# A change to a kernel

A Trainium2 kernel in raw Bass. Each change is traced through the code before it is run; then its result is given, and at the end why.

## The inputs

From the reference program:

~~~python
D_MODEL = 1024
BATCH = 1
SEQ = 1024
DEPTH = 1
DEC_BATCH = 1
DEC_SEQ = 32
PAST_LEN = 2048
CHUNK = 64
HEAD_DIM = 64
N_HEADS_DN = 8
N_HEADS_SB = 8
DN_WIDTH = N_HEADS_DN * HEAD_DIM
SB_WIDTH = N_HEADS_SB * HEAD_DIM
MIX_WIDTH = DN_WIDTH + SB_WIDTH
CONV_K = 4
CONV_DIM = 3 * DN_WIDTH
D_FF = 4 * D_MODEL
PLE_DIM = 256
SB_QBLOCK = 128
SB_SCALE = HEAD_DIM ** -0.5
NORM_EPS = 1e-6
SB_OFFSET = CONV_DIM + DN_WIDTH + 2 * N_HEADS_DN
IN_SPLITS = (CONV_DIM, CONV_DIM + DN_WIDTH, CONV_DIM + DN_WIDTH + N_HEADS_DN, SB_OFFSET,
             SB_OFFSET + SB_WIDTH, SB_OFFSET + 2 * SB_WIDTH)
IN_DIM = SB_OFFSET + 3 * SB_WIDTH
kernel_name = "hybrid_deltanet_stickbreak_stream_step"
_drawn_inputs = setup_inputs
def setup_inputs(seed: int = 0) -> dict:
    key = jax.random.key(seed)
    ks = jax.random.split(key, 32)
    f32 = jnp.float32
    def nrm(k, shape, scale):
        return jax.random.normal(k, shape, f32) * scale
    def gain(k, shape):
        return 1.0 + 0.05 * jax.random.normal(k, shape, f32)
    dt = jnp.exp(jax.random.uniform(ks[20], (DEPTH, N_HEADS_DN), f32, math.log(1e-3), math.log(1e-1)))
    return {
        "x_prompt": nrm(ks[0], (BATCH, SEQ, D_MODEL), 1.0),
        "x_sample": nrm(ks[1], (DEC_BATCH, DEC_SEQ, D_MODEL), 1.0),
        "cache_conv": nrm(ks[2], (DEPTH, DEC_BATCH, CONV_K - 1, CONV_DIM), 1.0),
        "state_delta": nrm(ks[3], (DEPTH, DEC_BATCH, N_HEADS_DN, HEAD_DIM, HEAD_DIM), 0.3),
        "cache_k": nrm(ks[4], (DEPTH, DEC_BATCH, PAST_LEN, N_HEADS_SB, HEAD_DIM), 1.0),
        "cache_v": nrm(ks[5], (DEPTH, DEC_BATCH, PAST_LEN, N_HEADS_SB, HEAD_DIM), 1.0),
        "p_prompt": nrm(ks[6], (DEPTH, BATCH, SEQ, PLE_DIM), 1.0),
        "p_sample": nrm(ks[7], (DEPTH, DEC_BATCH, DEC_SEQ, PLE_DIM), 1.0),
        "g_mix": gain(ks[8], (DEPTH, D_MODEL)),
        "w_in": nrm(ks[9], (DEPTH, D_MODEL, IN_DIM), D_MODEL ** -0.5),
        "conv_w": nrm(ks[10], (DEPTH, CONV_K, CONV_DIM), CONV_K ** -0.5),
        "a_log": jnp.log(jax.random.uniform(ks[11], (DEPTH, N_HEADS_DN), f32, 1.0, 16.0)),
        "dt_bias": dt + jnp.log(-jnp.expm1(-dt)),
        "g_out_dn": gain(ks[12], (DEPTH, HEAD_DIM)),
        "g_q_sb": gain(ks[13], (DEPTH, HEAD_DIM)),
        "g_k_sb": gain(ks[14], (DEPTH, HEAD_DIM)),
        "w_out": nrm(ks[15], (DEPTH, MIX_WIDTH, D_MODEL), MIX_WIDTH ** -0.5),
        "g_mlp": gain(ks[16], (DEPTH, D_MODEL)),
        "w_up": nrm(ks[17], (DEPTH, D_MODEL, D_FF), D_MODEL ** -0.5),
        "w_down": nrm(ks[18], (DEPTH, D_FF, D_MODEL), D_FF ** -0.5),
        "g_ple": gain(ks[19], (DEPTH, D_MODEL)),
        "w_ple_gate": nrm(ks[21], (DEPTH, D_MODEL, D_MODEL), D_MODEL ** -0.5),
        "w_ple_proj": nrm(ks[22], (DEPTH, PLE_DIM, D_MODEL), PLE_DIM ** -0.5),
    }
def setup_inputs(seed=0):
    import zlib
    import numpy as np
    out = dict(_drawn_inputs(seed))
    spreads = {}
    factors = {'g_out_dn': 3.507, 'g_q_sb': 5.949, 'g_ple': 29.689}
    for name, (base, spread) in spreads.items():
        noise = np.random.default_rng([zlib.crc32(name.encode()), seed]).standard_normal(out[name].shape)
        drawn = base * np.exp(spread * noise) if base else spread * noise
        out[name] = jnp.asarray(drawn.astype(out[name].dtype))
    for name, factor in factors.items():
        out[name] = (out[name] * factor).astype(out[name].dtype)
    return out
~~~

## The kernel

This version passes the check below. Parts that the changes do not touch are left out, as marked.

~~~python
from contextlib import ExitStack
import concourse.bass as bass
from concourse import mybir
F32 = mybir.dt.float32
F32R = mybir.dt.float32r
ALU = mybir.AluOpType
ACT = mybir.ActivationFunctionType
AX = mybir.AxisListType
P = 128
EPS = 1e-6
class Chain:
    def __init__(self, eng, sem):
        self.eng, self.sem, self.count, self.offset = eng, sem, 0, 0
# ... lines 14 to 17 left out
    def wait(self):
        self.eng.wait_ge(self.sem, self.count + self.offset)
    def link(self, instruction):
        self.mark(instruction)
        self.wait()
    def enter(self, i, per):
        self.start, self.per, self.offset = self.count, per, i * per
    def leave(self, trips):
        assert self.count - self.start == self.per, (self.count - self.start, self.per)
        self.count = self.start + self.per * trips
        self.offset = 0
def trunk_step(nc, x_prompt, x_sample, cache_conv, state_delta, cache_k, cache_v, p_prompt, p_sample, g_mix,
# ... lines 30 to 33 left out
    TP, TS = x_prompt.shape[1], x_sample.shape[1]
    T = TP + TS
    H, HD = a_log.shape[1], g_out_dn.shape[1]
    W = H * HD
# ... lines 38 to 41 left out
    KT = D // P
    NT = TP // P
    CH = T // 3
    WT = W // P
# ... lines 46 to 48 left out
    tile_rows = [P] * NT + [TS]
    NTT = len(tile_rows)
# ... lines 51 to 68 left out
    with ExitStack() as ctx:
        def sb(name, shape, dt=F32):
            return ctx.enter_context(nc.sbuf_tensor(name, shape, dt))
        def sem(name):
            return ctx.enter_context(nc.semaphore(name))
        act_hi = sb("act_hi", [P, KT, T], F32R)
        act_lo = sb("act_lo", [P, KT, T], F32R)
# ... lines 76 to 78 left out
        ident = sb("ident", [P, P])
        ones = sb("ones", [P, P])
        halves = sb("halves", [P, P])
        tri = sb("tri", [P, P])
        tri8 = sb("tri8", [P, P])
        neg_strict = sb("neg_strict", [P, P])
# ... lines 85 to 91 stand in the diff
        gates = sb("gates", [P, NTT, 2 * H])
        glog = sb("glog", [P, NTT, H])
        beta = sb("beta", [P, NTT, H])
        small = sb("small", [P, 64])
        heads_g = sb("heads_g", [P, 3, HD])
        dn_par = sb("dn_par", [P, 2, H])
        AW = 11776
        area = sb("area", [P, AW])
# ... lines 100 to 103 left out
        psum = ctx.enter_context(nc.psum_tensor("psum", [P, 8, 512], F32))
        def bank(b):
            return psum[:, b, :]
# ... lines 107 to 114 left out
        ab_split = sem("ab_split")
# ... lines 116 to 135 left out
        v_stored = sem("v_stored")
        z_silu = sem("z_silu")
# ... lines 138 to 143 stand in the diff
        dense_free = sem("dense_free")
        added = sem("added")
# ... lines 146 to 154 left out
        q_staged = sem("q_staged")
# ... lines 156 to 177 left out
        so_split = sem("so_split")
        c_loaded = sem("c_loaded")
        z_loaded = sem("z_loaded")
        gu_made = sem("gu_made")
        gc_ready = sem("gc_ready")
        eg_made = sem("eg_made")
# ... lines 184 to 189 stand in the diff
        sd2_made = sem("sd2_made")
        cn_made = sem("cn_made")
# ... lines 192 to 200 left out
        at_made = sem("at_made")
        qt_made = sem("qt_made")
        qg_made = sem("qg_made")
        m_ready = sem("m_ready")
        m_made = sem("m_made")
        t_ready = sem("t_ready")
        x_ready = sem("x_ready")
        t_made = sem("t_made")
        x_made = sem("x_made")
# ... lines 210 to 244 left out
        def carve(base, at, *shape):
            n = 1
            for d in shape:
                n *= d
            flat = base[:, at:at + n]
            if len(shape) == 1:
                return flat
            names = "abcd"[:len(shape)]
            return flat.rearrange(f"p ({' '.join(names)}) -> p {' '.join(names)}",
                                  **dict(zip(names, shape)))
# ... lines 255 to 262 left out
        tok0 = NTT * W
# ... lines 264 to 266 left out
        qk_buf = carve(area, tok0 + W, 2, HC)
        z_buf = carve(area, tok0 + 3 * W, 2, HC)
        XB = T + 6
        YB = T + 3
# ... lines 271 to 276 stand in the diff
        sp_e = carve(area, tok0 + 2 * NTT * H, NTT, H)
        tails_out = carve(area, tok0 + 4 * NTT * H, P)[0:72, :]
        ab_raw = sb("ab_raw", [P, KT, 2 * H])
        ab_hi = sb("ab_hi", [P, KT, 2 * H], F32R)
        ab_lo = sb("ab_lo", [P, KT, 2 * H], F32R)
# ... lines 282 to 300 left out
        d_gu = carve(area, 2560, H, P)
# ... lines 302 to 304 left out
        d_m = carve(area, 6144, H, P)
        d_t = carve(area, 7168, H, P)
        d_x = carve(area2, 2048, 2, H, P)
        d_at = carve(area, 8192, 2, H, P)
# ... lines 309 to 322 left out
        def place_of(h):
            return 4 * (h % 2) + h // 2
# ... lines 325 to 328 left out
        def value_banks(n):
            return psum[0:n, 6:8, 0:4 * HD].rearrange("p u (k d) -> p u k d", k=WT)
        def head_banks(b, rows, n):
            return psum[0:rows, b:b + 2, :].rearrange("p a (h t) -> p (a h) t", h=4)[:, :, 0:n]
# ... lines 333 to 339 stand in the diff
            return 2 * (LEVELS - 2) * c + 2 * (l - 1) + g + 1
        h_t = carve(area, 0, KT, T)
        wide = carve(area, KT * T, 3, T)
        xr_in = carve(area2, 0, 3, D)
        sg_buf = carve(area, KT * T, 2, 512)
        y_buf = carve(area, KT * T + 1024, 2, 512)
# ... lines 346 to 359 left out
        UNITS = 2 * NT
# ... lines 361 to 364 left out
        def _(sp):
# ... lines 366 to 375 left out
            for t, rows in enumerate(tile_rows):
# ... lines 377 to 379 left out
                if t == 2:
                    sp.dma_start(ab_raw[:], win[:, :, CD + W:SBCOL]).then_inc(ab_loaded, 16)
# ... lines 382 to 473 left out
        def _(pool):
# ... lines 475 to 485 left out
            own.wait()
            def keep(m, op, base, pattern, mult, fill=0.0):
                own.mark(pool.affine_select(out=m, in_=m, compare_op=op, fill=fill, base=base,
                                            pattern=pattern, channel_multiplier=mult))
            keep(ident[:], ALU.not_equal, 0, [[-1, P]], 1, 1.0)
            keep(tri[:], ALU.is_ge, 0, [[1, P]], -1)
            keep(tri8[:], ALU.is_ge, 0, [[1, P]], -1)
            keep(neg_strict[:], ALU.is_gt, 0, [[1, P]], -1)
            keep(below[:], ALU.is_gt, 0, [[-1, P]], 1)
# ... lines 495 to 501 stand in the diff
                keep(v, ALU.is_ge, -b, [[-2 * b, P // (2 * b)], [0, 2 * b]], 1)
                own.wait()
                keep(v, ALU.is_gt, 2 * b, [[2 * b, P // (2 * b)], [0, 2 * b]], -1)
                own.wait()
                keep(v, ALU.is_gt, b, [[0, P // (2 * b)], [-1, 2 * b]], 0)
            for j in range(4):
                own.wait()
                rows = below_s[TS * j:TS * (j + 1), 0, :]
                keep(rows, ALU.is_gt, 0, [[-1, TS]], 1)
            own.wait()
            own.mark(pool.tensor_scalar(below_s[:, 1, :], below_s[:, 0, :], -1.0, 1.0, ALU.mult, ALU.add))
            own.wait()
# ... lines 514 to 517 left out
            pool.tensor_tensor(ab_lo[:], ab_raw[:], ab_hi[:].bitcast(F32), ALU.subtract).then_inc(ab_split, 1)
            def split(turn, slot, used, count, hi=None, lo=None):
                hi = w_hi[:, slot, :] if hi is None else hi
                lo = w_lo[:, slot, :] if lo is None else lo
# ... lines 522 to 525 left out
                own.wait()
# ... lines 527 to 548 left out
            own.wait()
            pool.sem_inc(s_staged, 1)
            with pool.Fori(0, WT) as i:
                for j in range(UNITS):
                    u, t = j % 2, j // 2
                    pool.wait_ge(scores_ready, 1 + earlier(i, j, 2))
                    pool.wait_ge(q_staged, 1 + UNITS * i + j)
# ... lines 556 to 562 stand in the diff
                pool.wait_ge(dt_made, c + 1)
                own.link(tt(at, dt, b, ALU.mult))
                tt(at, at, neg_strict[0:n, 0:n].unsqueeze(1).to_broadcast([n, H, n]), ALU.mult).then_inc(dts_made, 1)
                pool.wait_ge(dts_made, c + 1)
                tt(qt, dt, tri8[0:n, 0:n].unsqueeze(1).to_broadcast([n, H, n]), ALU.mult).then_inc(dtq_made, 1)
                pool.wait_ge(dtq_made, c + 1)
                pool.wait_ge(cn_made, c + 1)
                eg = d_eg.rearrange("p (u k) t -> p u k t", u=2)
# ... lines 571 to 576 stand in the diff
                    s = NT % 2
                    pool.wait_ge(s_loaded, 16)
                el = d_el[:, s, :].rearrange("p (u k) -> p u k", u=2).unsqueeze(3)
# ... lines 580 to 595 stand in the diff
                own.enter(i, 4)
                for u in range(2):
                    split(i + 8, u, dense_ready, 4 * i + 2 * u + 10)
                own.leave(2)
# ... lines 600 to 610 left out
        def _(act):
# ... lines 612 to 615 left out
            act.activation(params[:], bank(7)[:, 0:100], ACT.Copy).then_inc(par_done, 1)
# ... lines 617 to 624 left out
            for t, rows in enumerate(tile_rows):
# ... lines 626 to 628 left out
                act.activation(act_hi[:, :, P * t:P * t + rows], token_banks(2 * (t % 2), rows),
                               ACT.Copy).then_inc(x_hi, 1)
            def place(y):
# ... lines 632 to 634 left out
                act.activation((q_t, k_t)[part][:, HT * h:HT * (h + 1), P * t:P * t + rows],
                               bank(2 + y % 2)[:, 0:HC].rearrange("p (k t) -> p k t", k=HT)[:, :, 0:rows],
                               ACT.Copy).then_inc(qk_placed, 1)
# ... lines 638 to 658 left out
            for y in range(2 * HALF, 3 * HALF):
                t, rows, c = y % NTT, tile_rows[y % NTT], HC * (y // NTT % 2)
                act.wait_ge(tok_ready, y + 1)
                act.activation(v_tok[0:rows, t, c:c + HC], bank(y % 2)[0:rows, 0:HC], ACT.Copy).then_inc(tok_free, 1)
# ... lines 663 to 665 left out
            for n in range(HALF):
# ... lines 667 to 671 left out
                act.wait_ge(z_made, n + 1)
                act.sem_inc(tok_free, 1)
# ... lines 674 to 679 stand in the diff
                for u in range(2):
                    own.mark(act.activation(into[:, 0:NT, a, u, :], both[:, 0:NT, a, :, u], ACT.Copy))
                    own.mark(act.activation(into[0:TS, NT, a, u, :], both[0:TS, NT, a, :, u], ACT.Copy))
            own.wait()
# ... lines 684 to 689 left out
            with act.Fori(0, 3) as i:
                own.enter(i, 8)
                for j in range(4):
                    m = 4 * i + j
                    act.wait_ge(dense_ready, m + 1)
                    own.wait()
# ... lines 696 to 703 left out
                    act.activation(x3[:, TP + 3:TP + 6].unsqueeze(2), hist[:, :, bass.ds(m, 1)], ACT.Copy).then_inc(xb_ready, 1)
# ... lines 705 to 712 left out
                    act.dma_start(dst[:, TP:T], cb[:, 0, TP + 3:T + 3]).then_inc(cs_stored, 16)
                own.leave(3)
            own.wait()
            act.sem_inc(tails_made, 1)
            act.wait_ge(tails_t, 1)
            act.activation(tails_out, bank(7)[0:72, 0:P], ACT.Copy).then_inc(tails_c, 1)
# ... lines 719 to 751 left out
            for g in range(2):
# ... lines 753 to 762 left out
                for n in range(5):
                    act.wait_ge(s_turned, 5 * g + n + 1)
                    rows, w = (P, 512) if n < 4 else (TS, P)
                    act.activation(at_buf[0:rows, n % 2, 0:w], bank(4 + n % 2)[0:rows, 0:w],
                                   ACT.Copy).then_inc(s_placed, 1)
                act.wait_ge(so_ready, g + 1)
                act.activation(o_buf[:, g, 0:HD], bank(7)[:, 0:HD], ACT.Copy).then_inc(so_copied, 1)
            act.wait_ge(so_split, 2)
            def prepare(c, s, n, first=False):
# ... lines 772 to 780 left out
                act.activation(d_el[:, s, :].unsqueeze(2), d_eg[:, :, n - 1:n], ACT.Copy).then_inc(el_made, 1)
# ... lines 782 to 789 left out
                act.activation(d_v[0:n, s, :], bank(7)[0:n, :], ACT.Copy).then_inc(kv_placed, 1)
            def output(c, n):
# ... lines 792 to 795 left out
                act.activation(small[0:n, 8:16], small[0:n, 0:8], ACT.Sqrt, scale=1.0 / HD,
                               bias=eps[0:n, :]).then_inc(osd_made, 1)
# ... lines 798 to 811 stand in the diff
            for t, rows in enumerate(tile_rows):
                act.wait_ge(xr_turned, t + 1)
                act.activation(h_t[:, :, P * t:P * t + rows], token_banks(2 * (t % 2), rows),
                               ACT.Copy).then_inc(h_placed, 1)
            def norm_squares(n, tiles):
# ... lines 817 to 824 left out
                for k in range(KT):
                    act.wait_ge(ntmp, KT * n + k + 1)
                    act.activation(act_hi[:, k, :], wide[:, k % 2, :], ACT.Copy).then_inc(nhi, 1)
# ... lines 828 to 839 left out
            for t, rows in enumerate(tile_rows):
                act.wait_ge(p_turned, t + 1)
                act.activation(hid_hi[:, 0:2, P * t:P * t + rows],
                               bank(6 + t % 2)[:, 0:256].rearrange("p (k t) -> p k t", k=2)[:, :, 0:rows],
                               ACT.Copy).then_inc(p_hi, 1)
# ... lines 845 to 851 left out
        def _(dve):
# ... lines 853 to 909 left out
            with dve.Fori(0, 3) as i:
                own.enter(i, 12)
                for j in range(4):
# ... lines 913 to 917 left out
                    for tap in range(4):
# ... lines 919 to 924 left out
                        else:
                            dve.scalar_tensor_tensor(out=yb, in0=x3[:, tap:tap + YB], scalar=w, in1=yb,
                                                     op0=ALU.mult, op1=ALU.add).then_inc(y_ready, 1)
# ... lines 928 to 937 left out
            with dve.Fori(0, WT) as i:
                own.enter(i, 3 * UNITS + 2 * NT)
                for j in range(UNITS):
                    u, w = j % 2, P * (j // 2 + 1)
                    keep, sig = keep_buf[:, u, :], sig_buf[:, u, :]
                    dve.wait_ge(sig_made, 1 + UNITS * i + j + 1)
# ... lines 944 to 947 left out
                    dve.tensor_tensor(sig[:, 0:w - 1], sig[:, 0:w - 1], keep[:, 1:w], ALU.mult).then_inc(att_made, 1)
# ... lines 949 to 953 left out
            for g in range(2):
# ... lines 955 to 959 left out
                dve.tensor_tensor(sig_s[:, 0:SW - 1], sig_s[:, 0:SW - 1], keep_s[:, 1:SW],
                                  ALU.mult).then_inc(s_att, 1)
                dve.wait_ge(so_turned, g + 1)
                src = psum[:, 5:7, 64:64 + TS]
                dst = act_hi[:, WT + 2 * g:WT + 2 * g + 2, TP:T]
                own.link(dve.tensor_copy(dst, src))
                dve.tensor_tensor(act_lo[:, WT + 2 * g:WT + 2 * g + 2, TP:T], src, dst.bitcast(F32),
# ... lines 967 to 976 stand in the diff
                   ALU.subtract).then_inc(t0_made, 1)
            def unit_norms(c, n):
# ... lines 979 to 981 left out
                tt(d_cn[:, :, 0:n], d_c[:, 0:KT, 0:n], rs, ALU.mult).then_inc(cn_made, 1)
            def decayed_queries(c, s, n):
                dve.wait_ge(cn_made, c + 1)
                for u in range(2):
                    rows = slice(HD * u, HD * (u + 1))
                    dve.scalar_tensor_tensor(out=d_qg[rows, s, :, 0:n], in0=d_cn[rows, 0:WT, 0:n], scalar=HD ** -0.5,
                                             in1=d_eg[rows, 4 * u:4 * u + 4, 0:n], op0=ALU.mult,
                                             op1=ALU.mult).then_inc(qg_made, 1)
            def decayed_keys(c, s, n):
# ... lines 991 to 993 left out
                tt(heads(d_kd[:, s], n), heads(bank(6), n), per_head(last, n, HD), ALU.mult).then_inc(kd_made, 1)
            def key_matrix(c, s, n):
                dve.wait_ge(g_ready, c + 1)
                dve.wait_ge(dts_made, c + 1)
                at = d_at[0:n, s, :, 0:n]
                tt(at, head_banks(4, n, n), at, ALU.mult).then_inc(at_made, 1)
            def query_matrix(c, s, n):
                dve.wait_ge(qk_ready, c + 1)
                dve.wait_ge(dtq_made, c + 1)
                qt = d_qt[0:n, s, :, 0:n]
                tt(qt, head_banks(6, n, n), qt, ALU.mult).then_inc(qt_made, 1)
            def rest_of_values(c, s, n):
                dve.wait_ge(ks_ready, c + 1)
                dve.wait_ge(kv_placed, c + 1)
                tt(heads(d_r, n), heads(d_v[:, s], n), value_banks(n), ALU.subtract).then_inc(r_made, 1)
            def new_values(c, n):
                dve.wait_ge(vn_ready, c + 1)
                b = per_head(beta[0:n, bass.ds(c, 1), :].rearrange("p o h -> p (o h)"), n, HD)
                tt(heads(d_vn, n), heads(bank(5), n), b, ALU.mult).then_inc(vn_made, 1)
            def new_state(c):
                dve.wait_ge(ds_ready, c + 1)
                dve.wait_ge(sdec_made, c + 1)
                tt(d_s, bank(5)[:, 0:4 * HD].rearrange("p (k e) -> p k e", k=WT), d_sd, ALU.add).then_inc(s_new, 1)
            def output_squares(c, n):
                dve.wait_ge(osq_made, c + 1)
                dve.tensor_reduce(small[0:n, 0:8], d_oq[0:n, :].rearrange("p (h d) -> p h d", h=H), AX.X,
                                  ALU.add).then_inc(ored_made, 1)
            def normed_output(c, n):
# ... lines 1022 to 1025 left out
                tt(d_on[0:n, :], d_on[0:n, :], d_z[0:n, :], ALU.mult).then_inc(on_made, 1)
            def split_output(c, n):
# ... lines 1028 to 1030 left out
                tt(act_lo[:, 0:WT, cols], src, act_hi[:, 0:WT, cols].bitcast(F32), ALU.subtract).then_inc(mix_split, 1)
            def mask(c, l, n):
                for g in range(2):
                    dve.wait_ge(m_ready, step_of(c, l, g))
# ... lines 1035 to 1056 stand in the diff
                        new_values(c - 1, P)
                    if scanned and l == 2:
                        output_squares(c - 1, P)
                    if prepared and l == 4:
# ... lines 1061 to 1071 stand in the diff
                        normed_output(c - 1, P)
                    if scanned and l == 3:
                        split_output(c - 1, P)
                    if prepared and l == 3:
                        decay_differences(c + 1, prepared)
                    if prepared and l == 4:
# ... lines 1078 to 1084 stand in the diff
            decayed_keys(0, 0, P)
            key_matrix(0, 0, P)
            query_matrix(0, 0, P)
# ... lines 1088 to 1101 left out
            def add_tile(J, b, k):
                dve.wait_ge(dense_ready, J + 1)
                h3 = h_t[:, k, :].rearrange("p o (c t) -> p (o c) t", c=3)
                dve.tensor_tensor(h3, psum[:, b:b + 3, 0:CH], h3, ALU.add).then_inc(added, 1)
# ... lines 1106 to 1109 left out
            def norm_scale(n, gain):
                dve.wait_ge(nsd, n + 1)
                own.link(dve.reciprocal(wide[:, 2, :], wide[:, 2, :]))
                def scaled(k):
                    dve.scalar_tensor_tensor(out=wide[:, k % 2, :], in0=h_t[:, k, :],
                                             scalar=params[:, gain + k:gain + k + 1], in1=wide[:, 2, :],
                                             op0=ALU.mult, op1=ALU.mult).then_inc(ntmp, 1)
# ... lines 1117 to 1152 left out
        def _(pe):
# ... lines 1154 to 1160 left out
            pe.transpose(bank(7)[:, 0:100], param_rows[0:100, :], ident[0:100, 0:100]).then_inc(par_t, 1)
# ... lines 1162 to 1170 left out
            def token_product(out, rows, t, w_h, w_l, K=KT, hi=act_hi, lo=act_lo):
                cols = slice(P * t, P * t + rows)
                for k in range(K):
                    pe.matmul(out, hi[:, k, cols], w_h(k), start=(k == 0), stop=False)
                    pe.matmul(out, hi[:, k, cols], w_l(k), start=False, stop=False)
                    last = pe.matmul(out, lo[:, k, cols], w_h(k), start=False, stop=(k == K - 1))
                return last
# ... lines 1178 to 1186 left out
            for b in range(8):
                pe.wait_ge(w_split, b + 1)
                for t, rows in enumerate(tile_rows):
                    y = NTT * b + t
                    pe.wait_ge(tok_free, y + 1)
                    token_product(bank(y % 2)[0:rows, 0:HC], rows, t, lambda k: whi_cols[:, b % 2, k, :],
# ... lines 1193 to 1213 stand in the diff
                for j in range(4):
                    slot, mm = j // 2, j % 2
# ... lines 1216 to 1222 left out
            pe.transpose(bank(7)[0:72, 0:P], tails[:].rearrange("p a i m -> p (a i m)"), ident[:]).then_inc(tails_t, 1)
            def scores(i, j):
                u, w = j % 2, P * (j // 2 + 1)
                pe.wait_ge(q_staged, 1 + UNITS * i + j + 1)
# ... lines 1227 to 1233 left out
            def turn_out(i, t):
                pe.wait_ge(o_copied, NT * i + t + 1)
                pe.transpose(bank(6 + t % 2)[:, P:2 * P], o_buf[:, t % 2, :], ident[:]).then_inc(o_turned, 1)
            def turn_weights(i, j):
                pe.wait_ge(att_made, UNITS * i + j + 1)
                pe.wait_ge(att_placed, 1 + UNITS * i + j)
# ... lines 1240 to 1243 left out
            def values(i, j):
                u, t = j % 2, j // 2
                pe.wait_ge(att_placed, 1 + UNITS * i + j + 1)
# ... lines 1247 to 1319 left out
            def group(b, h, n):
                return bank(b + h % 2)[0:n, P * (h // 2):P * (h // 2) + n]
# ... lines 1322 to 1344 left out
            def turn_keys(c, n):
                pe.wait_ge(cn_made, c + 1)
# ... lines 1347 to 1363 left out
            def values_of_state(c, s, n):
# ... lines 1365 to 1367 left out
                    last = pe.matmul(value(h, n), d_kg[half(h), s, h // 2, 0:n], d_s[half(h), h // 2, :],
                                     start=True, stop=True)
                last.then_inc(ks_ready, 1)
            def solved_values(c, s, n):
                pe.wait_ge(r_made, c + 1)
                for h in range(H):
                    cols = slice(HD * h, HD * (h + 1))
                    last = pe.matmul(bank(5)[0:n, cols], d_x[0:n, s, place_of(h), 0:n], d_r[0:n, cols],
                                     start=True, stop=True)
# ... lines 1377 to 1392 left out
            def turn_outputs(c, n):
                pe.wait_ge(on_made, c + 1)
# ... lines 1395 to 1433 stand in the diff
                    if scanned and l == 1:
                        solved_values(c - 1, 1 - s, P)
                    if prepared and l == 3:
# ... lines 1437 to 1443 stand in the diff
                        turn_outputs(c - 1, P)
                    if prepared and l == 3:
                        square_sums(c + 1, prepared)
                    if prepared and l == 4:
# ... lines 1448 to 1456 left out
            with pe.Fori(0, (NT - 2) // 2) as i:
                for u in range(2):
                    inverse(2 * i + u + 1, 1 - u, P, True, P)
            inverse(NT - 1, (NT - 1) % 2, P, True, TS)
            inverse(NT, NT % 2, TS, True, None)
            pe.wait_ge(s_loaded, 16)
            pe.wait_ge(x_made, step_of(NT, levels_of(TS) - 1, 1))
            values_of_state(NT, NT % 2, TS)
            solved_values(NT, NT % 2, TS)
            outputs(NT, NT % 2, TS)
            turn_outputs(NT, TS)
            pe.wait_ge(mix_split, 1 + CHUNKS)
            for t, rows in enumerate(tile_rows):
# ... lines 1470 to 1497 left out
            with pe.Fori(0, ROUNDS) as g:
                for j in range(PER):
# ... lines 1500 to 1503 left out
                    if j < 4:
# ... lines 1505 to 1507 left out
                        last = dense(3 * (j % 2), lambda k: whi_cols[:, slot, k, P * mm:P * mm + P],
                                     lambda k: wlo_cols[:, slot, k, P * mm:P * mm + P],
                                     before=(lambda k: pe.wait_ge(nlo, k + 1)) if j == 0 else None)
                    else:
# ... lines 1512 to 1514 left out
                        last = dense(3 * (j % 2), lambda k: whi_down[:, slot, k, P * mm:P * mm + P],
                                     lambda k: wlo_down[:, slot, k, P * mm:P * mm + P], 4, hid_hi, hid_lo,
                                     before=(lambda k: pe.wait_ge(hid_split, 1 + 4 * g + k + 1)) if j == 4 else None)
# ... lines 1518 to 1571 left out
~~~

## The check

Each version is built for the chip and then run in the instruction-level simulator with its race detector on. The run must end, and the outputs must be finite and agree with the reference within bounds. A version can fail by a data race, a semaphore race, a deadlock, NaN or inf, wrong values, a read of memory that it has not written, or a refusal by the build. The simulator fills memory that was never written with NaN and refuses most reads of bytes that still belong to an earlier tile.

## Change 1, to the kernel above

~~~diff
--- before.py
+++ after.py
@@ -85,7 +85,7 @@
         below = sb("below", [P, P])
         not_below = sb("not_below", [P, P])
         LEVELS = 7
-        level = sb("level", [P, LEVELS, P])
+        level = sb("level", [P, LEVELS - 1, P])
         eps = sb("eps", [P, 1])
         below_s = sb("below_s", [P, 2, TS])
         params = sb("params", [P, 100])
@@ -138,6 +138,8 @@
         z_made = sem("z_made")
         z_stored = [sem("z_stored0"), sem("z_stored1")]
         ab_ready = sem("ab_ready")
+        ab_copied = sem("ab_copied")
+        ab_turned = sem("ab_turned")
         ga = sem("ga")
         gd = sem("gd")
         dense_ready = sem("dense_ready")
@@ -184,6 +186,8 @@
         t0_made = sem("t0_made")
         t1_made = sem("t1_made")
         el_made = sem("el_made")
+        x0_made = sem("x0_made")
+        t0_ready = sem("t0_ready")
         dt_made = sem("dt_made")
         sq2_made = sem("sq2_made")
         ss_ready = sem("ss_ready")
@@ -271,6 +275,8 @@
         xb = carve(area, tok0 + 5 * W, 2, XB)
         yb = carve(area, tok0 + 5 * W + 2 * XB, YB)
         cb = carve(area, tok0 + 5 * W + 2 * XB + YB, 1, YB)
+        ab_flat = carve(area, tok0 + 5 * W + 2 * XB, T)[0:2 * H, :]
+        ab_t = ab_flat.rearrange("p (c t) -> p c t", c=3)
         tails = sb("tails", [P, 2, 3, NC])
         sp_x = carve(area, tok0, 2, NTT, H)
         sp_x = (sp_x[:, 0, :, :], sp_x[:, 1, :, :])
@@ -333,7 +339,7 @@
         def levels_of(n):
             return n.bit_length() - 1
         def step_of(c, l, g):
-            return 2 * LEVELS * c + 2 * l + g + 1
+            return 2 * (LEVELS - 1) * c + 2 * (l - 1) + g + 1
         def t_step(c, l, g):
             return 2 * (LEVELS - 1) * c + 2 * l + g + 1
         def t_product(c, l, g):
@@ -495,7 +501,12 @@
             keep(not_below[:], ALU.is_ge, 0, [[1, P]], -1)
             keep(halves[:, 0:HD], ALU.is_gt, HD, [[0, HD]], -1)
             keep(halves[:, HD:P], ALU.is_ge, -HD, [[0, HD]], 1)
-            for l in range(LEVELS):
+            v = level[:, 0, :].rearrange("p (n c) -> p n c", c=2)
+            own.wait()
+            keep(v, ALU.is_equal, -1, [[2, P // 2], [1, 2]], -1)
+            own.wait()
+            keep(v, ALU.is_gt, 0, [[0, P // 2], [1, 2]], 0)
+            for l in range(1, LEVELS - 1):
                 b = 1 << l
                 v = level[:, l, :].rearrange("p (n c) -> p n c", c=2 * b)
                 own.wait()
@@ -556,7 +567,15 @@
                     rows = slice(HD * u, HD * (u + 1))
                     src = q_t[rows, bass.ds(i, 1), P * t:P * (t + 1)].rearrange("p o t -> p (o t)")
                     pool.tensor_tensor(q_stage[rows, u, :], src, ones[rows, :], ALU.mult).then_inc(q_staged, 1)
+            pool.wait_ge(q_staged, 1 + UNITS * WT)
+            pool.wait_ge(so_split, 2)
             tt = pool.tensor_tensor
+            def decay_logs(c, n, first=False):
+                if not first:
+                    pool.wait_ge(cn_made, c)
+                g = glog[0:n, bass.ds(c, 1), :].rearrange("p o h -> p h o").to_broadcast([n, H, n])
+                tt(d_gu[0:n, :, 0:n], tri[0:n, 0:n].unsqueeze(1).to_broadcast([n, H, n]), g,
+                   ALU.mult).then_inc(gu_made, 1)
             def decays(c, s, n):
                 b = beta[0:n, bass.ds(c, 1), :].rearrange("p o h -> p h o").to_broadcast([n, H, n])
                 dt, at, qt = (x[0:n, :, 0:n] for x in (d_dt, d_at[:, s], d_qt[:, s]))
@@ -571,6 +590,12 @@
                 own.link(tt(d_kg[0:HD, s, :, 0:n], d_cn[0:HD, WT:KT, 0:n], eg[0:HD, 0, :, 0:n], ALU.mult))
                 tt(d_kg[HD:P, s, :, 0:n], d_cn[HD:P, WT:KT, 0:n], eg[HD:P, 1, :, 0:n], ALU.mult).then_inc(kg_made, 1)
                 pool.wait_ge(kg_made, c + 1)
+            def first_level(c, s, n):
+                pool.wait_ge(at_made, c + 1)
+                at, x = d_at[0:n, s, :, 0:n], d_x[0:n, s, :, 0:n]
+                own.link(tt(x, at, level[0:n, 0, 0:n].unsqueeze(1).to_broadcast([n, H, n]), ALU.mult))
+                tt(x, x, ident[0:n, 0:n].unsqueeze(1).to_broadcast([n, H, n]), ALU.add).then_inc(x0_made, 1)
+                pool.wait_ge(x0_made, c + 1)
             def decay_state(c, s):
                 pool.wait_ge(s_new, c + 1)
                 if s is None:
@@ -580,16 +605,27 @@
                 own.link(tt(d_sd[0:HD], d_s[0:HD], el[0:HD, 0].to_broadcast([HD, WT, HD]), ALU.mult))
                 tt(d_sd[HD:P], d_s[HD:P], el[HD:P, 1].to_broadcast([HD, WT, HD]), ALU.mult).then_inc(sdec_made, 1)
                 pool.wait_ge(sdec_made, c + 1)
+            decay_logs(0, P, True)
             decays(0, 0, P)
+            decay_logs(1, P)
+            first_level(0, 0, P)
             decays(1, 1, P)
-            with pool.Fori(0, (NT - 2) // 2) as i:
-                own.enter(i, 6)
+            decay_logs(2, P)
+            first_level(1, 1, P)
+            with pool.Fori(0, (NT - 4) // 2) as i:
+                own.enter(i, 8)
                 for u in range(2):
                     decay_state(2 * i + u, u)
                     decays(2 * i + u + 2, u, P)
-                own.leave((NT - 2) // 2)
-            decay_state(NT - 2, (NT - 2) % 2)
-            decays(NT, NT % 2, TS)
+                    decay_logs(2 * i + u + 3, P)
+                    first_level(2 * i + u + 2, u, P)
+                own.leave((NT - 4) // 2)
+            for c in (NT - 4, NT - 3, NT - 2):
+                decay_state(c, c % 2)
+                decays(c + 2, c % 2, P if c + 2 < NT else TS)
+                if c + 3 <= NT:
+                    decay_logs(c + 3, P if c + 3 < NT else TS)
+                first_level(c + 2, c % 2, P if c + 2 < NT else TS)
             decay_state(NT - 1, (NT - 1) % 2)
             decay_state(NT, None)
             with pool.Fori(0, 2) as i:
@@ -674,6 +710,8 @@
                 act.dma_start(z_dram[P * t:P * t + rows, c:c + HC], z_buf[0:rows, n % 2, :])\
                    .then_inc(z_stored[n % 2], 16)
             act.wait_ge(ab_ready, 1)
+            act.activation(ab_t, psum[0:2 * H, 5:8, 0:CH], ACT.Copy).then_inc(ab_copied, 1)
+            act.wait_ge(ab_turned, 1)
             both = bank(6)[:, 0:2 * H * NTT].rearrange("p (t a k u) -> p t a k u", a=2, u=2, k=WT)
             into = gates[:].rearrange("p t (a u k) -> p t a u k", a=2, u=2)
             for a in range(2):
@@ -798,14 +836,38 @@
                 act.wait_ge(ot_ready, c + 1)
                 src = bank(5).rearrange("p (k t) -> p k t", k=WT)[:, :, 0:n]
                 act.activation(act_hi[:, 0:WT, bass.ds(P * c, n)], src, ACT.Copy).then_inc(mix_hi, 1)
+            def first_level(c, n):
+                for g in range(2):
+                    act.wait_ge(t0_ready, 2 * c + g + 1)
+                    act.activation(d_t[0:n, 4 * g:4 * g + 4, 0:n],
+                                   bank(g)[0:n, :].rearrange("p (h t) -> p h t", h=4)[:, :, 0:n],
+                                   ACT.Copy).then_inc(t_made, 1)
+            def last_level(c, s):
+                for g in range(2):
+                    act.wait_ge(m_ready, step_of(c, LEVELS - 1, g))
+                    act.activation(d_m[HD:P, 4 * g:4 * g + 4, 0:HD],
+                                   bank(g)[HD:P, :].rearrange("p (h t) -> p h t", h=4)[:, :, 0:HD],
+                                   ACT.Copy).then_inc(m_made, 1)
+                for g in range(2):
+                    act.wait_ge(x_ready, step_of(c, LEVELS - 1, g))
+                    act.activation(d_x[0:HD, s, 4 * g:4 * g + 4, HD:P],
+                                   bank(2 + g)[0:HD, :].rearrange("p (h t) -> p h t", h=4)[:, :, HD:P],
+                                   ACT.Copy).then_inc(x_made, 1)
             prepare(0, 0, P, True)
+            first_level(0, P)
             prepare(1, 1, P)
+            last_level(0, 0)
             with act.Fori(0, (NT - 2) // 2) as i:
                 for u in range(2):
+                    first_level(2 * i + u + 1, P)
                     output(2 * i + u, P)
                     prepare(2 * i + u + 2, u, P)
+                    last_level(2 * i + u + 1, 1 - u)
+            first_level(NT - 1, P)
             output(NT - 2, P)
             prepare(NT, NT % 2, TS)
+            last_level(NT - 1, (NT - 1) % 2)
+            first_level(NT, TS)
             output(NT - 1, P)
             output(NT, TS)
             act.wait_ge(s_stored, 32)
@@ -967,10 +1029,6 @@
                                   ALU.subtract).then_inc(so_split, 1)
             dve.memset(d_s, 0.0).then_inc(s_new, 1)
             tt = dve.tensor_tensor
-            def decay_logs(c, n):
-                square = [n, H, n]
-                g = glog[0:n, bass.ds(c, 1), :].rearrange("p o h -> p h o").to_broadcast(square)
-                tt(d_gu[0:n, :, 0:n], tri[0:n, 0:n].unsqueeze(1).to_broadcast(square), g, ALU.mult).then_inc(gu_made, 1)
             def decay_differences(c, n):
                 dve.wait_ge(eg_made, c + 1)
                 tt(d_dt[0:n, :, 0:n], head_banks(6, n, n), d_gc[0:n, :].unsqueeze(2).to_broadcast([n, H, n]),
@@ -1035,22 +1093,19 @@
                     tt(d_m[0:n, 4 * g:4 * g + 4, 0:n], bank(g)[0:n, :].rearrange("p (h t) -> p h t", h=4)[:, :, 0:n],
                        level[0:n, l, 0:n].unsqueeze(1).to_broadcast([n, 4, n]), ALU.mult).then_inc(m_made, 1)
             def renew(c, s, l, n):
-                eye = ident[0:n, 0:n].unsqueeze(1).to_broadcast([n, 4, n])
                 for g in range(2):
                     hs = slice(4 * g, 4 * g + 4)
-                    m, t_, x_ = d_m[0:n, hs, 0:n], d_t[0:n, hs, 0:n], d_x[0:n, s, hs, 0:n]
+                    t_, x_ = d_t[0:n, hs, 0:n], d_x[0:n, s, hs, 0:n]
                     pt, px = (bank(b + g)[0:n, :].rearrange("p (h t) -> p h t", h=4)[:, :, 0:n] for b in (0, 2))
-                    if l == 0:
-                        dve.wait_ge(m_made, step_of(c, l, g))
-                        tt(t_, m, eye, ALU.add).then_inc(t_made, 1)
-                    elif l < levels_of(n) - 1:
+                    if l < levels_of(n) - 1:
                         dve.wait_ge(t_ready, t_product(c, l, g))
                         tt(t_, pt, t_, ALU.add).then_inc(t_made, 1)
                     dve.wait_ge(x_ready, step_of(c, l, g))
-                    tt(x_, px, eye if l == 0 else x_, ALU.add).then_inc(x_made, 1)
+                    tt(x_, px, x_, ALU.add).then_inc(x_made, 1)
             def inverse(c, s, n, scanned, prepared):
                 for l in range(levels_of(n)):
-                    mask(c, l, n)
+                    if 0 < l < LEVELS - 1:
+                        mask(c, l, n)
                     if scanned and l == 0:
                         rest_of_values(c - 1, 1 - s, P)
                     if scanned and l == 1:
@@ -1061,11 +1116,8 @@
                         unit_norms(c + 1, prepared)
                     if prepared and l == 5:
                         decayed_keys(c + 1, 1 - s, prepared)
-                    if prepared and l == 6:
-                        query_matrix(c + 1, 1 - s, prepared)
-                    renew(c, s, l, n)
-                    if prepared and l == 0:
-                        decay_logs(c + 1, prepared)
+                    if 0 < l < LEVELS - 1:
+                        renew(c, s, l, n)
                     if scanned and l == 1:
                         new_state(c - 1)
                     if scanned and l == 2:
@@ -1078,7 +1130,8 @@
                         decayed_queries(c + 1, 1 - s, prepared)
                     if prepared and l == 5:
                         key_matrix(c + 1, 1 - s, prepared)
-            decay_logs(0, P)
+                    if prepared and l == 6:
+                        query_matrix(c + 1, 1 - s, prepared)
             decay_differences(0, P)
             unit_norms(0, P)
             decayed_queries(0, 0, P)
@@ -1193,21 +1246,23 @@
                                   lambda k: wlo_cols[:, b % 2, k, :]).then_inc(tok_ready, 1)
                     if 1 <= y <= 2 * HALF:
                         turn_qk(y - 1)
-            pe.wait_ge(ab_split, 1)
-            for t, rows in enumerate(tile_rows):
-                last = token_product(bank(6)[0:rows, 2 * H * t:2 * H * (t + 1)], rows, t,
-                                     lambda k: ab_hi[:, k, :], lambda k: ab_lo[:, k, :])
-            last.then_inc(ab_ready, 1)
-            def dense(base, lhs_hi, lhs_lo, K=KT, hi=act_hi, lo=act_lo, before=None):
+            def dense(base, lhs_hi, lhs_lo, K=KT, hi=act_hi, lo=act_lo, before=None, rows=P):
                 for k in range(K):
                     if before:
                         before(k)
                     for w, a in ((lhs_hi, hi), (lhs_hi, lo), (lhs_lo, hi)):
                         for c in range(3):
-                            last = pe.matmul(bank(base + c)[:, 0:CH], w(k), a[:, k, CH * c:CH * (c + 1)],
+                            last = pe.matmul(bank(base + c)[0:rows, 0:CH], w(k), a[:, k, CH * c:CH * (c + 1)],
                                              start=(k == 0 and w is lhs_hi and a is hi),
                                              stop=(k == K - 1 and w is lhs_lo))
                 return last
+            pe.wait_ge(ab_split, 1)
+            dense(5, lambda k: ab_hi[:, k, :], lambda k: ab_lo[:, k, :], rows=2 * H).then_inc(ab_ready, 1)
+            pe.wait_ge(ab_copied, 1)
+            for t, rows in enumerate(tile_rows):
+                last = pe.transpose(bank(6)[0:rows, 2 * H * t:2 * H * (t + 1)],
+                                    ab_flat[:, P * t:P * t + rows], ident[0:2 * H, 0:2 * H])
+            last.then_inc(ab_turned, 1)
             pe.wait_ge(tok_free, 4 * HALF + 2)
             pe.wait_ge(qk_placed, 2 * HALF)
             with pe.Fori(0, 3) as i:
@@ -1395,39 +1450,58 @@
                 for k in range(WT):
                     last = pe.transpose(bank(5)[:, P * k:P * k + n], d_on[0:n, P * k:P * (k + 1)], ident[0:n, 0:n])
                 last.then_inc(ot_ready, 1)
+            def first_level(c, s, n):
+                pe.wait_ge(x0_made, c + 1)
+                for g in range(2):
+                    for h in range(g, H, 2):
+                        last = pe.transpose(group(0, h, n), d_x[0:n, s, place_of(h), 0:n], ident[0:n, 0:n])
+                    last.then_inc(t0_ready, 1)
             def level_products(c, s, l, n):
                 for g in range(2):
-                    if l == 0:
-                        pe.wait_ge(at_made, c + 1)
-                    else:
-                        pe.wait_ge(t_made, t_step(c, l - 1, g))
+                    pe.wait_ge(t_made, t_step(c, l - 1, g))
                     for h in range(g, H, 2):
-                        if l == 0:
-                            last = pe.transpose(group(0, h, n), d_at[0:n, s, place_of(h), 0:n], ident[0:n, 0:n])
-                        else:
-                            last = pe.matmul(group(0, h, n), d_at[0:n, s, place_of(h), 0:n],
-                                             d_t[0:n, place_of(h), 0:n], start=True, stop=True)
+                        last = pe.matmul(group(0, h, n), d_at[0:n, s, place_of(h), 0:n],
+                                         d_t[0:n, place_of(h), 0:n], start=True, stop=True)
                     last.then_inc(m_ready, 1)
             def renewing_products(c, s, l, n):
                 for g in range(2):
                     pe.wait_ge(m_made, step_of(c, l, g))
-                    if l > 0:
+                    if l > 1:
                         pe.wait_ge(x_made, step_of(c, l - 1, g))
-                        if l < levels_of(n) - 1:
-                            for h in range(g, H, 2):
-                                last = pe.matmul(group(0, h, n), d_x[0:n, s, place_of(h), 0:n],
-                                                 d_m[0:n, place_of(h), 0:n], start=True, stop=True)
-                            last.then_inc(t_ready, 1)
+                    if l < levels_of(n) - 1:
+                        for h in range(g, H, 2):
+                            last = pe.matmul(group(0, h, n), d_x[0:n, s, place_of(h), 0:n],
+                                             d_m[0:n, place_of(h), 0:n], start=True, stop=True)
+                        last.then_inc(t_ready, 1)
                     for h in range(g, H, 2):
-                        m = d_m[0:n, place_of(h), 0:n]
-                        if l == 0:
-                            last = pe.transpose(group(2, h, n), m, ident[0:n, 0:n])
-                        else:
-                            last = pe.matmul(group(2, h, n), m, d_x[0:n, s, place_of(h), 0:n], start=True, stop=True)
+                        last = pe.matmul(group(2, h, n), d_m[0:n, place_of(h), 0:n], d_x[0:n, s, place_of(h), 0:n],
+                                         start=True, stop=True)
+                    last.then_inc(x_ready, 1)
+            def last_level_products(c, s):
+                for g in range(2):
+                    pe.wait_ge(t_made, t_step(c, LEVELS - 2, g))
+                    for h in range(g, H, 2):
+                        last = pe.matmul(bank(g)[:, P * (h // 2):P * (h // 2) + HD],
+                                         d_at[0:HD, s, place_of(h), :], d_t[0:HD, place_of(h), 0:HD],
+                                         start=True, stop=True)
+                    last.then_inc(m_ready, 1)
+            def last_renewing_products(c, s):
+                for g in range(2):
+                    pe.wait_ge(m_made, step_of(c, LEVELS - 1, g))
+                    pe.wait_ge(x_made, step_of(c, LEVELS - 2, g))
+                    for h in range(g, H, 2):
+                        last = pe.matmul(bank(2 + g)[:, P * (h // 2) + HD:P * (h // 2 + 1)],
+                                         d_m[HD:P, place_of(h), :], d_x[HD:P, s, place_of(h), HD:P],
+                                         start=True, stop=True)
                     last.then_inc(x_ready, 1)
             def inverse(c, s, n, scanned, prepared):
                 for l in range(levels_of(n)):
-                    level_products(c, s, l, n)
+                    if l == 0:
+                        first_level(c, s, n)
+                    elif l < LEVELS - 1:
+                        level_products(c, s, l, n)
+                    else:
+                        last_level_products(c, s)
                     if scanned and l == 0:
                         pe.wait_ge(qt_made, c + 1)
                         values_of_state(c - 1, 1 - s, P)
@@ -1437,7 +1511,10 @@
                         decay_sums(c + 1, prepared)
                     if prepared and l == 5:
                         key_products(c + 1, prepared)
-                    renewing_products(c, s, l, n)
+                    if 0 < l < LEVELS - 1:
+                        renewing_products(c, s, l, n)
+                    elif l:
+                        last_renewing_products(c, s)
                     if scanned and l == 1:
                         outputs(c - 1, 1 - s, P)
                     if scanned and l == 2:
~~~

### Trace

1. Hunks in order.
- `level` shrinks to 6 planes.
- New semaphores: `ab_copied`, `ab_turned`, `x0_made`, `t0_ready`.
- `ab_flat`/`ab_t` lie over `yb` in `area`.
- `step_of` becomes 12c + 2(l-1) + g + 1.
- Pool gets a new plane 0 mask, `decay_logs`, `first_level` and a new chunk schedule.
- ACT gets the `ab_t` copy, `first_level` (d_t) and `last_level` (d_m, d_x).
- DVE loses `decay_logs`, level 0 and level 6, and `query_matrix` moves.
- PE gets `dense(5, ..., rows=2*H)`, nine transposes into bank 6, `first_level`, and half-size last-level products.

2. Does `ab_flat` fit, and who else uses it? T = 1056, W = 512, NTT = 9, so tok0 = 4608. The start is 4608+2560+2124 = 9292 and the end 10348, inside `yb` (9292 to 10351) and below AW = 11776. The first `yb` write is in the DVE convolution. Its `xb` comes from ACT after `dense_ready`, and PE issues those products after the transposes. The Trainium skill says matmuls complete in program order, so the overlap is ordered.

3. Gate product. PE writes banks 5, 6, 7, rows 0:16, columns 0:352. ACT copies `psum[0:2 * H, 5:8, 0:CH]` and increments `ab_copied`. PE waits `ab_copied, 1` and transposes [16, rows] with a 16x16 identity into bank 6 columns 16t to 16t+16. ACT waits `ab_turned, 1` before reading. The start flag falls on k = 0, hi with hi, once per bank. Earlier visible work uses banks 0 to 3 and bank 7 for parameters, the latter read by ACT before its `x_hi` copies. Nothing collides in the printed lines.

4. Plane 0 mask. The first select keeps -1 + 2n + c - p == 0, so c = 1 gives p = 2n and c = 0 gives p = 2n-1. The second keeps c > 0. What remains is row 2n, column 2n+1, an upper mask, and it is applied to `at`, which `neg_strict` makes upper. x = at*mask + I, and T is its transpose. That is the former level 0 result. Planes 1 to 5 serve `0 < l < LEVELS - 1`; no plane 6 is read.

5. Last level algebra. m[64:128, 0:64] = at[:, 64:128]^T t[:, 0:64]. T is block diagonal in 64s by then, so K = rows 0:64 suffices. The x block [0:64, 64:128] is m^T x with K = rows 64:128, and the old block was zero, so a copy is right. `d_m[HD:P, place_of(h), :]` has stale level 5 columns 64:128; they only fill output rows 64:128, which ACT does not read. Both operands start at partition 64. Values hold.

6. Pool schedule. Prologue logs 0, 1, 2; loop trips i = 0, 1 cover c = 0..3 with logs 3..6; tail c = 4, 5, 6 gives logs 7, 8 and decays 6, 7, 8. Links per u: the old 3 plus one in `first_level`, so 8 per trip, matching `own.enter(i, 8)`. `decay_logs(c)` waits `cn_made, c`; `square_sums` follows `decay_sums` on PE at l = 3, so reads of `d_gu` are over. For the first write, `so_split, 2` carries DVE's past, which was the old writer's position.

7. Deadlock? For c = 1: PE `first_level` needs `x0_made` 2, from Pool after `at_made` 2, from DVE in inverse(0) at l = 5. ACT order is first_level(c), output(c-1), prepare(c+1), last_level(c), and PE supplies these at l = 0, 1 to 2, 3 to 4, 6. For chunk 8 (n = 32) levels are 0..4, and the tail waits `x_made` for step_of(8,4,1) = 104 = 96 + 8. No cycle shows.

8. Does anything order `solved_values(c-1)` after ACT's last x copy? At l = 1 PE first waits `t_made` t_step(c,0,g), incremented by ACT's `first_level(c)`, which follows `last_level(c-1)` in ACT's strict FIFO. The same wait covers reuse of banks 2 and 3 at l = 1.

9. Semaphores now incremented by two engines. `t_made`: ACT gives 12c+1 and 12c+2; PE waits for both in `level_products` l = 1 before any renewing product, so DVE's 12c+3 comes later. `m_made`: ACT gives 11 and 12; PE issues the level 6 products only after the level 5 renewing products, which waited for 9 and 10. Both are ordered.

10. `x_made`, c = 0. DVE `renew` at l = 5 does g=0: t, x (value 9), then g=1: `tt(t_, pt, t_, ALU.add).then_inc(t_made, 1)`, then `dve.wait_ge(x_ready, ...)` and `tt(x_, px, x_, ALU.add).then_inc(x_made, 1)` (meant as 10). PE `last_level_products` needs only `t_made` for g = 1, which precedes that x add. PE `last_renewing_products` g = 0 waits `m_made` 11 and `x_made` step_of(0,5,0) = 9, then increments `x_ready` to 11. ACT waits for 11, copies and increments `x_made`. Is ACT's increment ordered after DVE's x add for g = 1? PE's known facts are `t_made` 12 and `x_made` 9; ACT's are `m_ready` 12 and `x_ready` 11. Neither includes the add.

11. The consequence: PE at g = 1 waits `x_made` step_of(0,5,1) = 10. The count 10 can be 9 plus DVE's g = 1 add, or 9 plus ACT's g = 0 copy. In the second case PE overwrites part of bank 3 and reads `d_x` for g = 1 while DVE still adds there. Does a PE step between the two functions wait on DVE? At l = 6 the inserted steps are tests for l = 0, 1, 3, 5, so none. Could lines left out at the end of l = 5 add one? Those lines are not printed; the DVE events after `renew(5)` are `at_made` and later, which no printed PE line waits for there. ACT's `last_level` has only the `m_ready` and `x_ready` waits. The ambiguity repeats for all eight full chunks.

12. Weighing: layout, masks, algebra, trip counts and the other shared semaphores close. The one open fault is `x_made`, incremented by DVE and ACT without order around the wait for step_of(c, 5, 1). By timing DVE's add would probably land first, so values would look right, but nothing enforces it. The forecast is that the race detector reports a semaphore race on `x_made` in the first chunk; a bank 3 data race is the same fault seen second.

Verdict before the run: it fails with a semaphore race (chance of passing: 24 in 100).

### Result

The version failed with a semaphore race.

~~~text
SemaphoreRace: Activation (I-2128) increments semaphore 211:x_made from 10 to 11 and is not ordered after PE (I-7982)'s wait for it >= 10, which can be met by DVE (I-3671) (incremented it to 10) and also by this update: on hardware the wait may pass after either.
~~~

## Trying a fix

Steps 10 and 11 found this: PE (I-7982) waits `x_made` >= 10, meant for DVE's I-3671, yet Activation's I-2128 may supply that count. One PE wait for `step_of(c, LEVELS - 2, 1)` before either `x_ready` increment orders both Activation copies after DVE's additions.

~~~diff
--- before.py
+++ after.py
@@ -1487,7 +1487,7 @@
                     last.then_inc(m_ready, 1)
             def last_renewing_products(c, s):
+                pe.wait_ge(x_made, step_of(c, LEVELS - 2, 1))
                 for g in range(2):
                     pe.wait_ge(m_made, step_of(c, LEVELS - 1, g))
-                    pe.wait_ge(x_made, step_of(c, LEVELS - 2, g))
                     for h in range(g, H, 2):
                         last = pe.matmul(bank(2 + g)[:, P * (h // 2) + HD:P * (h // 2 + 1)],
~~~

Activation reaches `x_made` 11 only after `x_ready` 11, which PE now gives after its wait for 10, so only DVE can meet that wait. DVE's level 5 additions depend on products issued earlier, so no cycle arises. The next chunk's increments follow PE's wait for `t_made` from Activation. The remaining risk is a second fault hidden by the first, perhaps in the moved Pool work or the left-out lines; it weighs less than the closed ordering. Chance of passing: 85 in 100.

The patched version passed the check.

The pass confirms that neither this semaphore race nor another fault stops the patched version in the simulator; it was not run on a chip. The patch cures the fault. It gives up one overlap: PE's products for g = 0 in `last_renewing_products` may no longer start before DVE's level 5 addition to `d_x` for g = 1. A separate semaphore for the copies in `last_level`, with the counts of `x_made` adjusted, would keep that overlap.

## Why change 1 failed

For a wait for at least a count, an increment that the wait did not count is safe when it is ordered after that wait, or after the increments that the wait counted. Here Activation's increment was ordered after neither. Before the change DVE alone incremented `x_made`, in its own queue order.

A run of the failing version on the chip could go wrong. An early pass lets PE write part of bank 3 and read `d_x` while DVE still uses both. The Trainium skill's PSUM page says that such a collision raises an error and that colliding reads mostly return wrong data. This was not run.

The trace in hindsight. Steps 10 and 11 decided it, and they hold.

Step 9's account of `m_made` stands on recount: PE has waited for 9 and 10 before the level 6 products that allow ACT's 11. The count of `t_made` is also ordered. Step 11 left open whether unprinted lines after level 5 order the pair; the message settles that they do not. Step 12's bank 3 data race has the same missing order as its source, and the patched version supplies that order. Its pass also supports steps 2 to 7 on layout, masks, algebra and trip counts in the simulator.

To carry over. When a change moves part of a loop's work to another engine but keeps incrementing the same semaphore, check for every wait on it that each increment which the wait does not count is ordered after the wait, or after the increments that the wait counts.
